# A change to a kernel

A Trainium2 kernel in raw Bass. Each change is traced through the code before it is run; then its result is given, and at the end why.

## The inputs

From the reference program:

~~~python
D_MODEL = 1024
BATCH = 1
SEQ = 512
DEPTH = 2
GRID_W = 64
CTX_LEN = 256
EPS = 1e-6
N_MOD = 6
POOL_GROUPS = 4
POOL_GDIM = D_MODEL // 16
POOL_DIM = POOL_GROUPS * POOL_GDIM
POOL_WINDOWS = (2, 4, 8, 16)
SSD_HEADS = 4
SSD_HEAD_DIM = 64
SSD_INNER = SSD_HEADS * SSD_HEAD_DIM
SSD_GROUPS = 2
SSD_STATE = 64
SSD_CONV = 5
SSD_CHUNK = 128
SSD_DIRS = 2
SSD_XBC = SSD_INNER + 2 * SSD_GROUPS * SSD_STATE
SSD_PROJ = SSD_INNER + SSD_XBC + SSD_DIRS * SSD_HEADS
ATTN_HEADS = 4
ATTN_KV_HEADS = 2
HEAD_DIM = 128
ATTN_REP = ATTN_HEADS // ATTN_KV_HEADS
ATTN_DIM = ATTN_HEADS * HEAD_DIM
KV_DIM = ATTN_KV_HEADS * HEAD_DIM
ATTN_PROJ = ATTN_DIM + 2 * KV_DIM
Q_BLOCK = 128
ROPE_THETA = 10000.0
D_MIX = POOL_DIM + SSD_INNER + ATTN_DIM
D_IN = POOL_DIM + SSD_PROJ + ATTN_PROJ
D_FF = -(-(8 * D_MODEL) // (3 * 256)) * 256
kernel_name = 'hybrid_pool_ssd_gqa_dit_block'
_drawn_inputs = setup_inputs
def setup_inputs(seed: int = 0) -> dict:
    key = jax.random.key(seed)
    ks = jax.random.split(key, 24)
    f32 = jnp.float32
    def nrm(k, shape, scale):
        return jax.random.normal(k, shape, f32) * scale
    dt0 = jnp.exp(jax.random.uniform(ks[13], (DEPTH, SSD_DIRS, SSD_HEADS), f32, math.log(1e-3), math.log(1e-1)))
    return {
        'x': nrm(ks[0], (BATCH, SEQ, D_MODEL), 1.0),
        'c': nrm(ks[1], (BATCH, D_MODEL), 1.0),
        'ctx': nrm(ks[2], (BATCH, CTX_LEN, D_MODEL), 1.0),
        'c_ctx': nrm(ks[3], (D_MODEL,), 1.0),
        'norm1_w': 1.0 + nrm(ks[4], (DEPTH, D_MODEL), 0.05),
        'norm2_w': 1.0 + nrm(ks[5], (DEPTH, D_MODEL), 0.05),
        'w_mod': nrm(ks[6], (DEPTH, D_MODEL, N_MOD * D_MODEL), 0.5 * D_MODEL ** -0.5),
        'b_mod': nrm(ks[7], (DEPTH, N_MOD * D_MODEL), 0.02),
        'w_in': nrm(ks[8], (DEPTH, D_MODEL, D_IN), D_MODEL ** -0.5),
        'pool_w': nrm(ks[9], (DEPTH, POOL_GROUPS, POOL_GDIM, POOL_GDIM), POOL_GDIM ** -0.5),
        'pool_scale': 1.0 + nrm(ks[10], (DEPTH, POOL_DIM), 0.1),
        'conv_w': nrm(ks[11], (DEPTH, SSD_CONV, SSD_XBC), SSD_CONV ** -0.5),
        'conv_b': nrm(ks[12], (DEPTH, SSD_XBC), 0.02),
        'dt_bias': dt0 + jnp.log(-jnp.expm1(-dt0)),
        'a_log': jnp.log(jax.random.uniform(ks[14], (DEPTH, SSD_DIRS, SSD_HEADS), f32, 1.0, 16.0)),
        'd_skip': 1.0 + nrm(ks[15], (DEPTH, SSD_DIRS, SSD_HEADS), 0.1),
        'ssd_norm_w': 1.0 + nrm(ks[16], (DEPTH, SSD_INNER), 0.05),
        'q_norm_w': 1.0 + nrm(ks[17], (DEPTH, HEAD_DIM), 0.05),
        'k_norm_w': 1.0 + nrm(ks[18], (DEPTH, HEAD_DIM), 0.05),
        'w_out': nrm(ks[19], (DEPTH, D_MIX, D_MODEL), D_MIX ** -0.5),
        'w1': nrm(ks[20], (DEPTH, D_MODEL, D_FF), D_MODEL ** -0.5),
        'w3': nrm(ks[21], (DEPTH, D_MODEL, D_FF), D_MODEL ** -0.5),
        'w2': nrm(ks[22], (DEPTH, D_FF, D_MODEL), D_FF ** -0.5),
    }
def setup_inputs(seed=0):
    import zlib
    import numpy as np
    out = dict(_drawn_inputs(seed))
    spreads = {}
    factors = {'ctx': 4.852,
     'norm1_w': 3.055,
     'pool_scale': 2.761,
     'conv_b': 8.0,
     'd_skip': 8.0,
     'ssd_norm_w': 5.096,
     'q_norm_w': 8.0,
     'k_norm_w': 8.0}
    for name, (base, spread) in spreads.items():
        noise = np.random.default_rng([zlib.crc32(name.encode()), seed]).standard_normal(out[name].shape)
        drawn = base * np.exp(spread * noise) if base else spread * noise
        out[name] = jnp.asarray(drawn.astype(out[name].dtype))
    for name, factor in factors.items():
        out[name] = (out[name] * factor).astype(out[name].dtype)
    return out
~~~

## The kernel

This version passes the check below. Parts that the changes do not touch are left out, as marked.

~~~python
from contextlib import ExitStack
import numpy as np
import concourse.bass as bass
from concourse import mybir
ALU = mybir.AluOpType
ACT = mybir.ActivationFunctionType
F32 = mybir.dt.float32
F32R = mybir.dt.float32r
AX_X = mybir.AxisListType.X
P = 128
D = 1024
KC = D // P
CTX, SEQ = 256, 512
T = CTX + SEQ
TT = T // P
DEPTH = 2
EPS = 1e-6
GRID_W = 64
N_MOD = 6
POOL_DIM = 256
SSD_INNER = 256
HEADS = 4
HD_SSD = 64
DIRS = 2
ATT_HEADS, KV_HEADS, HEAD_DIM = 4, 2, 128
D_FF = 2816
OFF_POOL, OFF_Z, OFF_XBC, OFF_TOK = 0, 256, 512, 1024
N_DT = DIRS * HEADS
D_IN = OFF_TOK + N_DT + ATT_HEADS * HEAD_DIM + 2 * KV_HEADS * HEAD_DIM
PAD = 8
PW = PAD + CTX + 2 * PAD + SEQ + PAD
PC0, PL0 = PAD, PAD + CTX + 2 * PAD
POOL_WINDOWS = (2, 4, 8, 16)
N_FEAT = 8
N_TOK = 8
N_OUT = 8
FF_BLOCKS = (8, 8, 6)
N_TILES = N_FEAT + N_TOK + N_OUT + sum(2 * f + KC for f in FF_BLOCKS)
WT = 4 * 264
FEAT_COLS = (0, 128, 512, 640, 768, 896, 256, 384)
V_BMOD, V_N1, V_N2, V_PS, V_CB, V_CW, V_SN, V_C = 0, 48, 56, 64, 66, 70, 90, 92
N_VEC = (V_C + 2 * KC, V_C)
UNITS = ATT_HEADS * (SEQ // P + 1)
TR_A = 2 + 1 + KV_HEADS + ATT_HEADS + UNITS
TR_B = TR_A - ATT_HEADS
STATES = DIRS * (TT - 1)
INCS = dict(
    sq_ready=KC, acc_ready=KC - 2, ss_ready=1, root_ready=1, rstd_ready=1, t_ready=KC, h_hi_ready=KC,
    h_lo_ready=KC, xbc_ready=5, pads_zero=8, count_used=2, pooled_ready=2, qksq_ready=3, qkss_ready=3,
    qkrt_ready=3, qkn_ready=3, rope_s_ready=6, qk_ready=3, dt_in=1, dt_exp=2, a_ready=1, cs_pe=1, cs_ready=3,
    ws_ready=1, trA=TR_A, trA_out=TR_A, trB=TR_B, trB_out=TR_B, xw_ready=STATES, st_pe=STATES, st_ready=STATES,
    pm_pe=2, pm_out=2, s_ready=UNITS, max_ready=UNITS, exp_ready=UNITS, p_ready=UNITS, pv_pe=UNITS,
    pv_out=2 * ATT_HEADS, g_pe=TT, cb_pe=2 * TT, gm_ready=2 * TT, d_ready=TT, d_back_ready=TT, ecum_ready=2 * TT,
    e_ready=2 * TT, w_ready=TT, w_back_ready=TT, cdec_ready=2 * TT, xdt_ready=2 * TT, y_pe=TT, y_out=2 * TT, gz_ready=2,
    gsq_ready=2, gss_pe=4, gss_out=4, groot_ready=1, gn_done=6, m_hi_ready=KC, m_lo_ready=KC,
)
def shape_constants():
    j = np.arange(P)
    ident = np.eye(P)
# ... lines 60 to 63 left out
    ones = np.ones((P, P))
# ... lines 65 to 71 left out
    rc = np.tile(rc.reshape(SEQ // P, P, 1, HEAD_DIM).transpose(1, 0, 2, 3), (1, 1, 2, 1)).reshape(P, -1)
    rs = np.tile(rs.reshape(SEQ // P, P, 1, HEAD_DIM).transpose(1, 0, 2, 3), (1, 1, 2, 1)).reshape(P, -1)
# ... lines 74 to 84 left out
    def __init__(self, sem):
        self.sem, self.n, self.i, self.per, self.base = sem, 0, None, 0, 0
    def loop(self, i, per):
        self.i, self.per, self.base = i, per, self.n
    def end(self, count):
        assert self.n - self.base == self.per, (self.n - self.base, self.per)
        self.n, self.i = self.base + self.per * count, None
    def mark(self, ins):
        ins.then_inc(self.sem, 1)
        self.n += 1
        return self.n if self.i is None else self.i * self.per + self.n
def hybrid_kernel(nc, x, c, ctx, c_ctx, norm1_w, norm2_w, w_mod, b_mod, w_in, pool_w, pool_scale, conv_w,
                  conv_b, dt_bias, a_log, d_skip, ssd_norm_w, q_norm_w, k_norm_w, w_out, w1, w3, w2,
                  table, count, out):
    with ExitStack() as stack:
        usable = nc.sbuf_usable_end - nc.sbuf_base - 64
        stack.enter_context(nc.sbuf_tensor("arena", [P, usable // 4], F32))
# ... lines 102 to 104 left out
        def put(name, shape, dt=F32, at=None):
            size = 4 * int(np.prod(shape[1:]))
            if at is None:
                at, place[0] = place[0], place[0] + (size + 31) // 32 * 32
            assert at + size <= nc.sbuf_usable_end, (name, at, size)
            return nc.alloc_sbuf_tensor_at(name, shape, dt, offset=at)
        x_res = put("x_res", [P, KC, T])
# ... lines 112 to 120 left out
        ident, tri_le, tri_ge, tri_gt, tri_lt, ones = (tab[:, i * P:(i + 1) * P] for i in range(6))
# ... lines 122 to 133 left out
        eps = put("eps", [P, 1])
# ... lines 135 to 159 left out
        END = place[0]
# ... lines 161 to 170 left out
        w3_lo = [put("w3_lo0", [P, WT], F32R, at=G0 + 4 * WT), put("w3_lo1", [P, WT], F32R, at=G0 + 48 * T + 4 * WT)]
        g_hi = put("g_hi", [P, 8 * T], F32R, at=G0)
        g_lo = put("g_lo", [P, 8 * T], F32R, at=G0 + 32 * T)
        silu_a = put("silu_a", [P, T], at=G0 + 64 * T)
        g_f = put("g_f", [P, 2, T], at=G0 + 68 * T)
        N0 = END - 24 * T
        assert N0 >= G0 + 48 * T and N0 >= X0
        sq = put("sq", [P, 2, T], at=N0)
        sq_acc = put("sq_acc", [P, T], at=N0 + 8 * T)
        rstd = put("rstd", [P, T], at=N0 + 12 * T)
        nrm = put("nrm", [P, 2, T], at=N0 + 16 * T)
        assert G0 + 76 * T <= END
        x_in = put("x_in", [P, TT, D], at=G0)
        vrows = [put(f"vrows{l}", [P, P], at=G0 + 4 * TT * D + 512 * l) for l in range(DEPTH)]
        x_out = put("x_out", [P, KC, SEQ // P, P], at=H0)
        p_T = put("p_T", [P, 2, TT, P], at=H0)
        k_T = put("k_T", [P, KV_HEADS, T], at=H0 + 12288)
        q_T = put("q_T", [P, 2, T], at=H0 + 18432)
        S0 = H0 + 24576
# ... lines 190 to 198 left out
        banks = stack.enter_context(nc.psum_tensor("banks", [P, 8, 512], F32))
        flat = banks[:, :, :].rearrange("p b n -> p (b n)")
        def sem(name):
            return stack.enter_context(nc.semaphore(name))
# ... lines 203 to 215 left out
            sem(n) for n in ("mod_used", "rows_ready", "rows_T", "mods_ready", "gain_ready"))
        zeroed, vec_T, vec_ready, cond_ready = (sem(n) for n in ("zeroed", "vec_T", "vec_ready", "cond_ready"))
        xT_pe, xT_a, xT_b, small_act, small_ready = (
            sem(n) for n in ("xT_pe", "xT_a", "xT_b", "small_act", "small_ready"))
        s_dve, s_act, s_pool = sem("dve_order"), sem("act_order"), sem("pool_order")
        sq_ready = sem("sq_ready")
        acc_ready = sem("acc_ready")
        ss_ready = sem("ss_ready")
        root_ready = sem("root_ready")
        rstd_ready = sem("rstd_ready")
        t_ready = sem("t_ready")
        h_hi_ready = sem("h_hi_ready")
        h_lo_ready = sem("h_lo_ready")
        xbc_ready = sem("xbc_ready")
        pads_zero = sem("pads_zero")
        count_used = sem("count_used")
        pooled_ready = sem("pooled_ready")
        qksq_ready = sem("qksq_ready")
        qkss_ready = sem("qkss_ready")
# ... lines 235 to 269 left out
        m_hi_ready, m_lo_ready = sem("m_hi_ready"), sem("m_lo_ready")
        o_pe = sem("o_pe")
        out_ready = sem("out_ready")
        def lat0(l, after_mixers=True):
            return CTX if l == DEPTH - 1 else 0
        def spans(l):
            return [(CTX, T)] if l == DEPTH - 1 else [(0, CTX), (CTX, T)]
        def bank_of(p, a, b):
            return flat[:, 1024 * p + 256 + a:1024 * p + 256 + b]
        def tr_bank(k):
            return 2 if k % 2 == 0 or k >= 5 else 0
        tile_base = [l * N_TILES for l in range(DEPTH)]
        up_base, down_base = [], []
        for l in range(DEPTH):
            n = tile_base[l] + N_FEAT + N_TOK + N_OUT
            ub, db = [], []
            for f in FF_BLOCKS:
                ub.append(n)
                db.append(n + 2 * f)
# ... lines 289 to 291 left out
        def pair_use(n):
            l, k = n // N_TILES, n % N_TILES
            return (l * (N_TILES - N_TOK) + (k if k < N_FEAT else k - N_TOK)) // 2 if not (
                N_FEAT <= k < N_FEAT + N_TOK) else (l * (N_TILES - N_TOK) + N_FEAT) // 2
        STEPS_AT = (3, 3, 2, 0)
        def part_base(l, part):
            return (l * N_MOD + part) * KC
# ... lines 299 to 349 left out
        def score_bank(u, two_buffers):
            return 4 if u >= two_buffers and (u - two_buffers) % 2 == 0 else 0
        block = stack.enter_context(nc.Block())
        @block.sync
        def _(sp):
            def vector_rows(l):
                for dst, n, src in (
                    (V_BMOD, 48, b_mod[l].rearrange("(r p) -> r p", p=P)), (V_N1, 8, norm1_w[l].rearrange("(r p) -> r p", p=P)),
                    (V_N2, 8, norm2_w[l].rearrange("(r p) -> r p", p=P)), (V_PS, 2, pool_scale[l].rearrange("(r p) -> r p", p=P)),
                    (V_CB, 4, conv_b[l].rearrange("(r p) -> r p", p=P)), (V_CW, 20, conv_w[l].rearrange("k (r p) -> (k r) p", p=P)),
                    (V_SN, 2, ssd_norm_w[l].rearrange("(r p) -> r p", p=P)),
                ):
                    sp.dma_start(vrows[l][dst:dst + n, :], src).then_inc(vrows_landed[l], 16)
                if l == 0:
                    sp.dma_start(vrows[0][V_C:V_C + 8, :], c[0].rearrange("(r p) -> r p", p=P)).then_inc(vrows_landed[0], 16)
                    sp.dma_start(vrows[0][V_C + 8:V_C + 16, :], c_ctx.rearrange("(r p) -> r p", p=P)).then_inc(vrows_landed[0], 16)
            def load_mod(l, part, kc, slot, used):
                if used is not None:
                    sp.wait_ge(mod_used, used)
                sp.dma_start(mod_ring[slot][:, :], w_mod[l, kc * P:(kc + 1) * P, bass.ds(part * D, D)]).then_inc(mod_landed[slot], 16)
            def load_tile(slot, need_lo, src, n_k, width):
                if need_lo is not None:
                    sp.wait_ge(lo_ready, need_lo)
                dst = raw[slot][:, 0:n_k * width].rearrange("p (k n) -> p k n", k=n_k)
                sp.dma_start(dst, src).then_inc(raw_landed[slot], 16)
            def cols(w, l, col, width=P, k0=0, n_k=KC):
                return w[l].rearrange("(k p) n -> p k n", p=P)[:, k0:k0 + n_k, bass.ds(col, width)]
            def small_parameters():
                def bcast(dst, src):
                    sp.dma_start(dst, src.partition_broadcast(P)).then_inc(small_landed, 16)
                sp.wait_ge(zeroed, 6 + DEPTH)
                for l in range(DEPTH):
# ... lines 382 to 386 left out
                    for half in range(2):
                        for ft in range(2):
                            sp.dma_start(pool_bd[l][64 * half:64 * half + 64, ft, 64 * half:64 * half + 64],
                                         pool_w[l, 2 * ft + half]).then_inc(small_landed, 16)
            sp.dma_start(ident, table[:, 0:P]).then_inc(ident_landed, 16)
            vector_rows(0)
            for s in range(2 * KC):
# ... lines 394 to 429 left out
                    def up(i, with_mod, first):
                        for j in range(4):
                            load_tile(j, i * 4 + (nb + j - 3), cols((w1, w3)[j % 2], l, i * (2 * P) + (f0 + j // 2) * P), KC, P)
                            for s in range(STEPS_AT[j] if with_mod else 0):
                                k = sum(STEPS_AT[:j]) + s
                                load_mod(l + 1, i, k, k % 4, i * KC + (part_base(l + 1, 0) + k - 3))
# ... lines 436 to 460 left out
        def _(pool):
            own = OwnOrder(s_pool)
            def link(ins):
                pool.wait_ge(s_pool, own.mark(ins))
            pool.memset(mod_rows[:, :], 0.0).then_inc(zeroed, 1)
            pool.memset(eps[:, :], EPS).then_inc(zeroed, 1)
            for s in range(4):
                pool.memset(raw[s][:, D:WT], 0.0).then_inc(zeroed, 1)
            for l in range(DEPTH):
                pool.memset(pool_bd[l][:, :, :], 0.0).then_inc(zeroed, 1)
            def sum_squares(n, r0):
                for j in range(1, KC - 1):
                    pool.wait_ge(sq_ready, n * INCS["sq_ready"] + j + 1)
                    if j > 1:
                        pool.wait_ge(acc_ready, n * INCS["acc_ready"] + j - 1)
                    in0 = sq[:, 0, r0:T] if j == 1 else sq_acc[:, r0:T]
                    pool.tensor_tensor(sq_acc[:, r0:T], in0, sq[:, j % 2, r0:T], ALU.add).then_inc(acc_ready, 1)
            for l in range(DEPTH):
                r0 = lat0(l)
# ... lines 480 to 492 left out
                for ft in range(2):
# ... lines 494 to 505 left out
                    link(pool.tensor_tensor(win_a[0:64, w0:w1_], win_a[0:64, w0:w1_], inv_n[0:64, w0:w1_], ALU.mult))
                    pool.tensor_tensor(win_a[64:P, w0:w1_], win_b[64:P, w0:w1_], inv_n[64:P, w0:w1_], ALU.mult).then_inc(count_used, 1)
                    pool.wait_ge(count_used, l * INCS["count_used"] + ft + 1)
                    pool.tensor_tensor(u[:, w0:w1_], win_a[:, w0:w1_], u[:, w0:w1_], ALU.subtract).then_inc(pooled_ready, 1)
# ... lines 510 to 559 left out
        def _(act):
            own = OwnOrder(s_act)
            def link(ins):
                act.wait_ge(s_act, own.mark(ins))
            act.wait_ge(vrows_landed[0], 16 * 9)
            def load_tokens(t):
                src = ctx[0, t * P:(t + 1) * P, :] if t < CTX // P else x[0, (t - CTX // P) * P:(t - CTX // P + 1) * P, :]
                act.dma_start(x_in[:, t, :], src).then_inc(x_landed[t], 16)
            for t in range(2):
                load_tokens(t)
            def vectors(l):
                act.wait_ge(vec_T, l + 1)
                n = N_VEC[l]
                act.activation(vecs[l][:, 0:n], banks[:, 4 + l, 0:n], ACT.Copy).then_inc(vec_ready, 1)
            def split_hi(n, i4=0):
                act.wait_ge(raw_landed[n % 4], i4 * 4 + 16 * (n // 4 + 1))
                if n >= 2:
                    act.wait_ge(tile_done, i4 + (n - 1))
                act.activation(w_hi[n % 2][:, :], raw[n % 4][:, :], ACT.Copy).then_inc(hi_ready, 1)
            def split_third_hi(n, which):
                act.wait_ge(raw_landed[n % 4], 16 * (n // 4 + 1))
                act.activation(w3_hi[which][:, :], raw[n % 4][:, :], ACT.Copy).then_inc(hi_ready, 1)
            def mod_rows_out(q):
                act.wait_ge(mod_used, KC * (q + 1))
                if q:
                    act.wait_ge(rows_T, q)
                for g in range(4):
                    act.activation(mod_rows[32 * g:32 * g + 2, :], banks[32 * g:32 * g + 2, 7, 0:256], ACT.Copy).then_inc(rows_ready, 1)
            def square_chunk(n, j, r0):
                if j >= 2:
                    act.wait_ge(acc_ready, n * INCS["acc_ready"] + max(1, j - 2))
                act.activation(sq[:, j % 2, r0:T], x_res[:, j, r0:T], ACT.Square).then_inc(sq_ready, 1)
            def mean_root(n, r0):
                act.wait_ge(ss_ready, n * INCS["ss_ready"] + 1)
                act.activation(rstd[:, r0:T], bank_of(2, r0, T), ACT.Sqrt, bias=eps[:, 0:1], scale=1.0 / D).then_inc(root_ready, 1)
            def norm(l, which, sp_, next_tile):
                n = 2 * l + which
                r0 = sp_[0][0]
                if n:
                    split_hi(next_tile + 1)
                    mean_root(n, r0)
                act.wait_ge(gain_ready, n + 1)
                for j in range(KC):
                    act.wait_ge(t_ready, n * INCS["t_ready"] + j + 1)
                    for a, b in sp_:
                        g = 0 if a == CTX else 1
                        m = own.mark(act.activation(nrm[:, j % 2, a:b], nrm[:, j % 2, a:b], ACT.Identity,
                                                    bias=mods[l][:, 3 * which, g, j:j + 1], scale=gain[l][:, which, g, j:j + 1]))
                    act.wait_ge(s_act, m)
                    act.activation(h_hi[:, j, r0:T], nrm[:, j % 2, r0:T], ACT.Copy).then_inc(h_hi_ready, 1)
                split_third_hi(next_tile + 2, which)
            act.wait_ge(zeroed, 6 + DEPTH)
# ... lines 612 to 630 left out
            for l in range(DEPTH):
# ... lines 632 to 637 left out
                def silu_xbc(k):
                    act.wait_ge(pair_free[k % 2], pair_use(base + 2 + k) + 1)
                    acc = conv_acc[:, k % 2, :]
                    if k < 2:
                        act.activation(x_T[:, k, :], acc, ACT.Silu).then_inc(xbc_ready, 1)
                    elif k == 2:
                        act.activation(b_T[:, :], acc, ACT.Silu).then_inc(xbc_ready, 1)
                    else:
                        act.activation(c_T[0:64, 0, :], conv_acc[0:64, k % 2, :], ACT.Silu).then_inc(xbc_ready, 1)
                        act.activation(c_T[64:P, 1, :], conv_acc[64:P, k % 2, :], ACT.Silu).then_inc(xbc_ready, 1)
                for n in range(N_FEAT):
                    N = base + n
                    if n >= 2:
                        split_hi(N + 1)
                    if n < 2:
                        act.wait_ge(tile_done, N + 1)
                        if l < DEPTH - 1:
                            act.activation(pool_u[:, n, PC0:PC0 + CTX], bank_of(n % 2, 0, CTX), ACT.Copy)
                        act.activation(pool_u[:, n, PL0:PL0 + SEQ], bank_of(n % 2, CTX, T), ACT.Copy).then_inc(pair_free[n % 2], 1)
                    if 3 <= n <= 6:
                        silu_xbc(n - 3)
# ... lines 659 to 668 left out
                    if n >= 6:
                        act.wait_ge(tile_done, N + 1)
                        act.activation(silu_z[:, n - 6, r0:T], bank_of(n % 2, r0, T), ACT.Silu).then_inc(pair_free[n % 2], 1)
                for n in range(N_TOK):
                    N = base + N_FEAT + n
# ... lines 674 to 677 left out
                    if n % 2 == 0:
                        if 1 <= b:
                            act.wait_ge(qkss_ready, l * INCS["qkss_ready"] + b)
                            act.activation(qk_rt[:, b - 1, :], qk_ss[:, b - 1, :], ACT.Sqrt, bias=eps[:, 0:1],
                                           scale=1.0 / HEAD_DIM).then_inc(qkrt_ready, 1)
                        continue
                    for t in range(TT):
# ... lines 685 to 699 left out
                    if b == 1:
                        act.wait_ge(dt_in, l * INCS["dt_in"] + 1)
                        act.activation(dt_n[:, :, :], dt_n[:, :, :], ACT.Exp).then_inc(dt_exp, 1)
                        act.wait_ge(dt_exp, l * INCS["dt_exp"] + 1)
                        act.activation(dt_n[:, :, :], dt_n[:, :, :], ACT.Ln, bias=ones[:, 0:1]).then_inc(dt_exp, 1)
                ev, units, two_buffers = mixer_events(l)
                nA = n_pv = n_y = n_gs = 0
                job_of = {}
                for e in ev:
                    if e[0] == "tr":
# ... lines 710 to 717 left out
                        else:
                            act.activation(q_T[:, e[2] % 2, CTX:T], src, ACT.Copy, scale=float(HEAD_DIM) ** -0.5).then_inc(trA_out, 1)
                        nA += 1
                    elif e[0] == "cs":
# ... lines 722 to 762 left out
                    elif e[0] == "ssd":
# ... lines 764 to 775 left out
                        act.wait_ge(d_back_ready, l * INCS["d_back_ready"] + n_y + 1)
                        act.activation(e_in[:, 1, :, :], e_in[:, 1, :, :], ACT.Exp, scale=-1.0).then_inc(e_ready, 1)
                        n_y += 1
                    elif e[0] == "gz":
# ... lines 780 to 788 left out
                    elif e[0] == "gr":
                        act.wait_ge(gss_out, l * INCS["gss_out"] + n_gs)
                        act.activation(gn_r[:, :, r0:T], gn_r[:, :, r0:T], ACT.Sqrt, bias=eps[:, 0:1], scale=1.0 / P).then_inc(groot_ready, 1)
                act.wait_ge(gn_done, l * INCS["gn_done"] + 2 * (T - r0) // 256)
                act.wait_ge(pv_out, l * INCS["pv_out"] + n_pv)
# ... lines 794 to 800 left out
                for b, nf in enumerate(FF_BLOCKS):
                    nb = up_base[l][b]
                    gb = (l * sum(FF_BLOCKS) + sum(FF_BLOCKS[:b]))
                    def up(i, first=False, mod_part=None):
                        for j in range(4):
                            if not first or j >= 2:
# ... lines 807 to 810 left out
                            if j % 2 == 0:
                                act.wait_ge(tile_done, i * 4 + (nb + j + 1))
                                act.activation(silu_a[:, r0:T], bank_of(0, r0, T), ACT.Silu).then_inc(pair_free[0], 1)
                            else:
                                f = j // 2
# ... lines 816 to 828 left out
                    def out_chunk(j):
                        act.wait_ge(o_pe, j + 1)
                        act.activation(x_out[:, j, :, :], banks[:, 4 + j % 2, :].rearrange("p (t n) -> p t n", n=P), ACT.Copy)\
                            .then_inc(out_ready, 1)
                    for n in range(KC):
                        N = down_base[l][b] + n
# ... lines 835 to 844 left out
        def _(dve):
            own = OwnOrder(s_dve)
            def link(ins):
                dve.wait_ge(s_dve, own.mark(ins))
            def as_f32(ap):
                return ap.bitcast(F32)
            def split_lo(n, i4=0):
                dve.wait_ge(hi_ready, i4 + (n + 1))
                dve.tensor_tensor(w_lo[n % 2][:, :], raw[n % 4][:, :], as_f32(w_hi[n % 2][:, :]), ALU.subtract).then_inc(lo_ready, 1)
            def split_third_lo(n, which):
                dve.wait_ge(hi_ready, n + 1)
                dve.tensor_tensor(w3_lo[which][:, :], raw[n % 4][:, :], as_f32(w3_hi[which][:, :]), ALU.subtract).then_inc(lo_ready, 1)
            def mod_bias(l, part):
                q = l * N_MOD + part
                dve.wait_ge(rows_T, q + 1)
                for t in range(2):
                    rows = banks[:, 6, P * t:P * t + P].rearrange("p (g r) -> p r g", g=4)[:, 0:2, :]
                    v0 = V_BMOD + KC * part + t
                    bias = vecs[l][:, v0:v0 + 7:2].unsqueeze(1).to_broadcast([P, 2, 4])
                    dve.tensor_tensor(mods[l][:, part, :, t:KC:2], rows, bias, ALU.add).then_inc(mods_ready, 1)
            def make_gain(l, which):
                dve.wait_ge(mods_ready, 2 * (l * N_MOD + 2 + 3 * which))
                v0 = (V_N1, V_N2)[which]
                dve.scalar_tensor_tensor(gain[l][:, which, :, :], mods[l][:, 1 + 3 * which, :, :], 1.0,
                                         vecs[l][:, v0:v0 + KC].unsqueeze(1).to_broadcast([P, 2, KC]),
                                         ALU.add, ALU.mult).then_inc(gain_ready, 1)
            def root_inverse(n, r0):
                dve.wait_ge(root_ready, n * INCS["root_ready"] + 1)
                dve.reciprocal(rstd[:, r0:T], rstd[:, r0:T]).then_inc(rstd_ready, 1)
                dve.wait_ge(rstd_ready, n * INCS["rstd_ready"] + 1)
            def norm(l, which, sp_, next_tile):
                n = 2 * l + which
                r0 = sp_[0][0]
                if n:
                    split_lo(next_tile + 1)
                    root_inverse(n, r0)
                def low(j):
                    dve.wait_ge(h_hi_ready, n * INCS["h_hi_ready"] + j + 1)
                    dve.tensor_tensor(h_lo[:, j, r0:T], nrm[:, j % 2, r0:T], as_f32(h_hi[:, j, r0:T]), ALU.subtract)\
                        .then_inc(h_lo_ready, 1)
                for j in range(KC):
                    if j >= 2:
                        low(j - 2)
                        dve.wait_ge(h_lo_ready, n * KC + j - 1)
                    dve.tensor_tensor(nrm[:, j % 2, r0:T], x_res[:, j, r0:T], rstd[:, r0:T], ALU.mult).then_inc(t_ready, 1)
                low(KC - 2)
                low(KC - 1)
                split_third_lo(next_tile + 2, which)
            def gated_add(l, part, j, n, sp_):
                dve.wait_ge(tile_done, n + 1)
                for k, (a, b) in enumerate(sp_):
                    g = 0 if a == CTX else 1
                    ins = dve.scalar_tensor_tensor(x_res[:, j, a:b], bank_of(n % 2, a, b), mods[l][:, part, g, j:j + 1],
                                                   x_res[:, j, a:b], ALU.mult, ALU.add)
                    if k == len(sp_) - 1:
                        ins.then_inc(pair_free[n % 2], 1)
# ... lines 901 to 905 left out
            for j in range(1, KC - 1):
                dve.wait_ge(sq_ready, j + 1)
                if j > 1:
                    dve.wait_ge(acc_ready, j - 1)
                dve.tensor_tensor(sq_acc[:, :], sq[:, 0, :] if j == 1 else sq_acc[:, :], sq[:, j % 2, :], ALU.add).then_inc(acc_ready, 1)
                if j == 1:
                    mod_bias(0, 0)
# ... lines 913 to 917 left out
            for l in range(DEPTH):
# ... lines 919 to 922 left out
                def conv(k):
                    N = base + 2 + k
# ... lines 925 to 929 left out
                    def w(tap):
                        c0 = V_CW + 4 * tap + k
                        return vecs[l][:, c0:c0 + 1]
# ... lines 933 to 947 left out
                for n in range(N_FEAT):
# ... lines 949 to 954 left out
                    if n == 6 and l == 0:
                        dve.wait_ge(small_act, DEPTH)
                        for k in range(DEPTH):
                            dve.tensor_scalar(neg_a[k][:, :], neg_a[k][:, :], -1.0, None, ALU.mult).then_inc(small_ready, 1)
                            for half in range(2):
                                rows = slice(64 * half, 64 * half + 64)
                                dve.tensor_tensor(skip[k][rows, :], skip2[k][rows, half:HEADS:2],
                                                  skip2[k][rows, HEADS + half:2 * HEADS:2], ALU.add).then_inc(small_ready, 1)
                def reduce_heads(b):
                    dve.wait_ge(qksq_ready, l * INCS["qksq_ready"] + b + 1)
                    dve.tensor_reduce(qk_ss[:, b, :], qk_sq[:, :, :], AX_X, ALU.add).then_inc(qkss_ready, 1)
                def scale_heads(b):
                    dve.wait_ge(qkrt_ready, l * INCS["qkrt_ready"] + b + 1)
                    link(dve.reciprocal(qk_rt[:, b, :], qk_rt[:, b, :]))
                    for t in range(TT):
                        for h in range(2):
                            v = qk[:, b, t, P * h:P * h + P]
                            ins = dve.scalar_tensor_tensor(v, v, qk_rt[:, b, 2 * t + h:2 * t + h + 1], qk_w[l][:, b // 2, :],
                                                           ALU.mult, ALU.mult)
                    ins.then_inc(qkn_ready, 1)
                def rotate(b):
                    dve.wait_ge(rope_s_ready, l * INCS["rope_s_ready"] + 2 * b + 2)
                    v = qk[:, b, 2:TT, :].rearrange("p t n -> p (t n)")
                    link(dve.tensor_tensor(v, v, rope_c, ALU.mult))
                    dve.tensor_tensor(v, v, rope_t[:, :], ALU.add).then_inc(qk_ready, 1)
                for n in range(N_TOK):
# ... lines 981 to 993 left out
                    if n == 5:
                        dve.wait_ge(dt_exp, l * INCS["dt_exp"] + 2)
                        link(dve.tensor_tensor(dts[:, :, :], dt_m[:, :, :], dt_n[:, :, :], ALU.add))
                        dve.tensor_tensor(a_tok[:, :, :], dts[:, :, :], neg_a[l][:, :].unsqueeze(1).to_broadcast([P, TT, N_DT]),
                                          ALU.mult).then_inc(a_ready, 1)
                    if n >= 2 and n % 2 == 0:
                        reduce_heads(n // 2 - 1)
# ... lines 1001 to 1008 left out
                def scale_probs(u, t):
                    dve.wait_ge(exp_ready, l * INCS["exp_ready"] + u + 1)
                    if t < 0:
                        link(dve.reciprocal(p_inv[:, u % 2, 0:2], p_sum[:, u % 2, 0:2]))
                        for q in range(2):
                            v = probs[:, u % 3, 256 * q:256 * q + 256]
                            ins = dve.tensor_scalar(v, v, p_inv[:, u % 2, q:q + 1], None, ALU.mult)
                        ins.then_inc(p_ready, 1)
                    else:
                        link(dve.reciprocal(p_inv[:, u % 2, 0:1], p_sum[:, u % 2, 0:1]))
                        v = probs[:, u % 3, :]
                        dve.tensor_scalar(v, v, p_inv[:, u % 2, 0:1], None, ALU.mult).then_inc(p_ready, 1)
                def y_evac(cc, k):
                    dve.wait_ge(y_pe, l * INCS["y_pe"] + k + 1)
                    for ft in range(2):
                        dve.scalar_tensor_tensor(mix[:, 2 + ft, cc * P:(cc + 1) * P], x_T[:, ft, cc * P:(cc + 1) * P],
                                                 skip[l][:, ft:ft + 1], banks[:, 6, ft * P:(ft + 1) * P],
                                                 ALU.mult, ALU.add).then_inc(y_out, 1)
                for e in ev:
# ... lines 1028 to 1066 left out
                    elif e[0] == "S":
# ... lines 1068 to 1073 left out
                        if t < 0:
                            dve.tensor_reduce(neg_max[:, u % 2, 0:2], banks[:, sb, :].rearrange("p (q n) -> p q n", q=2), AX_X,
                                              ALU.max, negate=True).then_inc(max_ready, 1)
                        else:
                            dve.tensor_reduce(neg_max[:, u % 2, 0:1], flat[:, 512 * sb:512 * sb + T], AX_X, ALU.max, negate=True).then_inc(max_ready, 1)
                    elif e[0] == "trP":
                        u, (h, t) = e[1], e[2]
# ... lines 1081 to 1090 left out
                    elif e[0] == "ssd":
# ... lines 1092 to 1098 left out
                        for d, tri in ((0, tri_le), (1, tri_ge)):
                            dve.tensor_tensor(g_mask[:, d, :, :], banks[:, 6, 256:512].rearrange("p (g s) -> p g s", g=2),
                                              tri.unsqueeze(1).to_broadcast([P, 2, P]), ALU.mult).then_inc(gm_ready, 1)
                        n_y += 1
                    elif e[0] == "ssd_y":
# ... lines 1104 to 1109 left out
                    elif e[0] == "gz":
                        dve.wait_ge(y_out, l * INCS["y_out"] + 2 * n_y)
                        v = mix[:, 2 + e[1], r0:T]
                        dve.tensor_tensor(v, v, silu_z[:, e[1], r0:T], ALU.mult).then_inc(gz_ready, 1)
                    elif e[0] == "gi":
                        ft, a = e[1], e[2]
# ... lines 1116 to 1123 left out
                for n in range(N_OUT):
                    N = base + N_FEAT + N_TOK + n
# ... lines 1126 to 1128 left out
                for b, nf in enumerate(FF_BLOCKS):
                    nb = up_base[l][b]
                    gb = l * sum(FF_BLOCKS) + sum(FF_BLOCKS[:b])
                    def up(i, first=False):
                        m = pair_use(nb)
                        def g_low(f):
                            dve.wait_ge(g_hi_ready, i * 2 + (gb + f + 1))
                            at = bass.ds(i * (2 * T) + f * T + r0, T - r0)
                            dve.tensor_tensor(g_lo[:, at], g_f[:, f, r0:T], as_f32(g_hi[:, at]), ALU.subtract).then_inc(g_lo_ready, 1)
# ... lines 1138 to 1161 left out
                    for n in range(KC):
                        N = down_base[l][b] + n
# ... lines 1164 to 1167 left out
        def _(pe):
            def mod_step(l, part, kc, i=0):
                q = l * N_MOD + part
                s = q * KC + kc
                if kc == 0:
                    if q > 0 or i > 0:
                        pe.wait_ge(rows_ready, i * 4 + 4 * q)
                pe.wait_ge(mod_landed[kc % 4], i * 32 + 16 * (s // 4 + 1))
                for g in range(4):
                    ins = pe.matmul(banks[32 * g:32 * g + 2, 7, 0:256], cond[:, :, kc], mod_ring[kc % 4][:, 256 * g:256 * g + 256],
                                    start=(kc == 0), stop=(kc == KC - 1))
                ins.then_inc(mod_used, 1)
            def mod_turn(l, part, i=0):
                q = l * N_MOD + part
                pe.wait_ge(rows_ready, i * 4 + 4 * (q + 1))
                if q > 0 or i > 0:
                    pe.wait_ge(mods_ready, i * 2 + 2 * q)
                for t in range(2):
                    ins = pe.transpose(banks[:, 6, P * t:P * t + P], mod_rows[:, P * t:P * t + P], ident)
                ins.then_inc(rows_T, 1)
            def sum_over_features(n, sp_):
                pe.wait_ge(acc_ready, n * INCS["acc_ready"] + KC - 2)
                for a, b in sp_:
                    pe.matmul(bank_of(2, a, b), ones, sq_acc[:, a:b], start=True, stop=False)
                pe.wait_ge(sq_ready, n * INCS["sq_ready"] + KC)
                for a, b in sp_:
                    ins = pe.matmul(bank_of(2, a, b), ones, sq[:, (KC - 1) % 2, a:b], start=False, stop=True)
                ins.then_inc(ss_ready, 1)
            def dense(n, x_hi, x_lo, n_k, sp_, i=0, chunk_ready=None, third=None):
                dense_tiles((n,), x_hi, x_lo, n_k, (sp_,), i, chunk_ready, third)
            def dense_tiles(tiles, x_hi, x_lo, n_k, spans_, i=0, chunk_ready=None, third=None):
                for n in tiles:
                    pe.wait_ge(lo_ready, i * 4 + (n + 1))
                    if pair_use(n) > 0 or i > 0:
                        pe.wait_ge(pair_free[n % 2], i * 2 + pair_use(n))
                for k in range(n_k):
                    if chunk_ready is not None:
                        pe.wait_ge(chunk_ready[0], chunk_ready[1] + k + 1)
                    w = slice(k * P, (k + 1) * P)
                    for n, sp_ in zip(tiles, spans_):
                        p = n % 2
                        hi, lo = (w_hi[p], w_lo[p]) if third is None else (w3_hi[third], w3_lo[third])
                        for q, (ws, xs) in enumerate(((hi, x_hi), (hi, x_lo), (lo, x_hi))):
                            for a, b in sp_:
                                ins = pe.matmul(bank_of(p, a, b), ws[:, w], xs(k, a, b), start=(k == 0 and q == 0),
                                                stop=(k == n_k - 1 and q == 2))
                        if k == n_k - 1:
                            ins.then_inc(tile_done, 1)
            def h_of(t):
                return lambda k, a, b: t[:, k, a:b]
            def g_of(t):
                return lambda k, a, b: t[:, k * T + a:k * T + b]
            def mod_steps(j, l, part, i=0):
                for s in range(STEPS_AT[j]):
                    mod_step(l, part, sum(STEPS_AT[:j]) + s, i)
            def vectors(l):
                pe.wait_ge(vrows_landed[l], 16 * (9 if l == 0 else 7))
                pe.transpose(banks[:, 4 + l, 0:N_VEC[l]], vrows[l][0:N_VEC[l], :], ident[0:N_VEC[l], 0:N_VEC[l]]).then_inc(vec_T, 1)
            pe.wait_ge(ident_landed, 16)
            vectors(0)
# ... lines 1228 to 1249 left out
            for l in range(DEPTH):
                base = tile_base[l]
                sp_ = spans(l)
                both = [(0, CTX), (CTX, T)]
                pe.wait_ge(mods_ready, 2 * (l * N_MOD + 2))
                if l:
                    sum_over_features(2 * l, both)
                if l:
                    mod_steps(0, l, 2)
                dense_tiles((base, base + 1), h_of(h_hi), h_of(h_lo), KC, (sp_, sp_), chunk_ready=(h_lo_ready, 2 * l * KC))
                if l == 0:
                    mod_steps(0, l, 2)
                for n in range(2, N_FEAT):
                    dense(base + n, h_of(h_hi), h_of(h_lo), KC, both if n < 6 else sp_, third=0 if n == 2 else None)
                    mod_steps(n - 1 if n < 4 else n % 4, l, 2 + n // 4)
                    if n % 4 == 3:
                        mod_turn(l, 2 + n // 4)
                    if n == 3 and l == 0:
                        vectors(1)
# ... lines 1269 to 1319 left out
                for e in ev:
# ... lines 1321 to 1332 left out
                    elif e[0] == "cs":
                        pe.wait_ge(a_ready, l * INCS["a_ready"] + 1)
                        pe.wait_ge(mods_ready, 2 * (l + 1) * N_MOD)
                        for col, tri, d in ((0, tri_le, 0), (24, tri_ge, 1), (48, tri_gt, 0), (72, tri_lt, 1)):
                            pe.matmul(banks[:, 7, col:col + 24], tri, a_tok[:, :, 4 * d:4 * d + 4], start=True, stop=True)
                        pe.matmul(banks[:, 7, 96:144], ones, a_tok[:, :, :], start=True, stop=True).then_inc(cs_pe, 1)
                    elif e[0] == "pool":
                        pe.wait_ge(cs_ready, l * INCS["cs_ready"] + 3)
# ... lines 1341 to 1396 left out
                    elif e[0] == "ssd":
# ... lines 1398 to 1410 left out
                        pe.matmul(banks[:, 6, 256:512].rearrange("p (g s) -> p g s", g=2), b_T[:, cc * P:(cc + 1) * P],
                                  c_T[:, :, cc * P:(cc + 1) * P], start=True, stop=True).then_inc(g_pe, 1)
                        n_y += 1
                    elif e[0] == "ssd_y":
# ... lines 1415 to 1425 left out
                    elif e[0] == "gs":
# ... lines 1427 to 1430 left out
                        else:
                            pe.wait_ge(y_out, l * INCS["y_out"] + 2 * n_y)
                        pe.matmul(banks[:, 6, 0:b - a], ones, gn_sq[:, a:b], start=True, stop=True).then_inc(gss_pe, 1)
                        n_gs += 1
                for n in range(0, N_OUT, 4):
                    for j in range(4):
                        dense(base + N_FEAT + N_TOK + n + j, h_of(h_hi), h_of(h_lo), KC, sp_,
                              chunk_ready=(m_lo_ready, l * KC) if n + j == 0 else None)
                sum_over_features(2 * l + 1, sp_)
                for b, nf in enumerate(FF_BLOCKS):
                    nb = up_base[l][b]
                    def up(i, with_mod=False, first=False):
                        if first:
                            if with_mod:
                                mod_steps(0, l + 1, 0, i)
                            dense_tiles((nb, nb + 1), h_of(h_hi), h_of(h_lo), KC, (sp_, sp_), i, (h_lo_ready, (2 * l + 1) * KC))
                        for j in range(2 if first else 0, 4):
                            dense(nb + j, h_of(h_hi), h_of(h_lo), KC, sp_, i, third=1 if first and j == 2 else None)
                            if with_mod:
                                mod_steps(j - 1 if first else j, l + 1, 0, i)
                        if with_mod:
                            mod_turn(l + 1, 0, i)
                    at = 0
                    if b == 0:
                        up(0, l < DEPTH - 1, True)
# ... lines 1456 to 1463 left out
                        def transpose_out(j):
                            n = down_base[l][b] + j
                            pe.wait_ge(pair_free[n % 2], pair_use(n) + 1)
                            if j >= 2:
                                pe.wait_ge(out_ready, j - 1)
                            for t in range(SEQ // P):
                                ins = pe.transpose(banks[:, 4 + j % 2, t * P:(t + 1) * P], x_res[:, j, CTX + t * P:CTX + (t + 1) * P], ident)
                            ins.then_inc(o_pe, 1)
# ... lines 1472 to 1480 left out
_INS = ['x', 'c', 'ctx', 'c_ctx', 'norm1_w', 'norm2_w', 'w_mod', 'b_mod', 'w_in', 'pool_w', 'pool_scale', 'conv_w', 'conv_b',
        'dt_bias', 'a_log', 'd_skip', 'ssd_norm_w', 'q_norm_w', 'k_norm_w', 'w_out', 'w1', 'w3', 'w2']
_OUTS = [((1, SEQ, D), 'float32')]
def kernel(**inputs):
# ... lines 1485 to 1491 left out
    for name, a in [(n, inputs[n]) for n in _INS] + [("table", table), ("count", count)]:
        a = _np.ascontiguousarray(a)
        arrays[f"in_{name}_dram"] = a
        args.append(nc.dram_tensor(f"in_{name}_dram", a.shape, _mybir.dt.from_np(a.dtype), kind="ExternalInput").ap())
    for i, (shape, dtype) in enumerate(_OUTS):
        dt = _mybir.dt.from_np(_np.dtype(dtype))
        args.append(nc.dram_tensor(f"out_{i}_dram", shape, dt, kind="ExternalOutput").ap())
# ... lines 1499 to 1503 left out
~~~

## The check

Each version is built for the chip and then run in the instruction-level simulator with its race detector on. The run must end, and the outputs must be finite and agree with the reference within bounds. A version can fail by a data race, a semaphore race, a deadlock, NaN or inf, wrong values, a read of memory that it has not written, or a refusal by the build. The simulator fills memory that was never written with NaN and refuses most reads of bytes that still belong to an earlier tile. The race detector takes semaphore waits and drains, with what follows from them, as order. Queue order serves between TensorE's matmuls and transposes, except in the row-tile case below; on another engine it does not order a compute instruction's write after an earlier compute instruction's read, whatever the distance. It also counts as data races, when nothing orders them, two engines on one PSUM bank and 32-partition quadrant, reads included; two matmuls from different row tiles of one tiling mode into one bank and quadrant; and two Pool instructions in which different Q7 cores both read or both write the same 16 partitions, the cores being counted from each operand's start partition. A wait on an engine's compute instruction covers its earlier compute instructions. Most reads of SBUF or PSUM bytes last written under another tensor's name are refused, padding included.

## Change 1, to the kernel above

~~~diff
--- before.py
+++ after.py
@@ -45,7 +45,7 @@
 TR_B = TR_A - ATT_HEADS
 STATES = DIRS * (TT - 1)
 INCS = dict(
-    sq_ready=KC, acc_ready=KC - 2, ss_ready=1, root_ready=1, rstd_ready=1, t_ready=KC, h_hi_ready=KC,
+    sq_ready=KC, acc_ready=KC - 2, ss_ready=1, root_ready=1, rstd_ready=1, rstd_pe=1, t_ready=KC, h_hi_ready=KC,
     h_lo_ready=KC, xbc_ready=5, pads_zero=8, count_used=2, pooled_ready=2, qksq_ready=3, qkss_ready=3,
     qkrt_ready=3, qkn_ready=3, rope_s_ready=6, qk_ready=3, dt_in=1, dt_exp=2, a_ready=1, cs_pe=1, cs_ready=3,
     ws_ready=1, trA=TR_A, trA_out=TR_A, trB=TR_B, trB_out=TR_B, xw_ready=STATES, st_pe=STATES, st_ready=STATES,
@@ -177,7 +177,7 @@
         assert N0 >= G0 + 48 * T and N0 >= X0
         sq = put("sq", [P, 2, T], at=N0)
         sq_acc = put("sq_acc", [P, T], at=N0 + 8 * T)
-        rstd = put("rstd", [P, T], at=N0 + 12 * T)
+        rstd = put("rstd", [P, T // 4], at=N0 + 12 * T)
         nrm = put("nrm", [P, 2, T], at=N0 + 16 * T)
         assert G0 + 76 * T <= END
         x_in = put("x_in", [P, TT, D], at=G0)
@@ -222,7 +222,7 @@
         acc_ready = sem("acc_ready")
         ss_ready = sem("ss_ready")
         root_ready = sem("root_ready")
-        rstd_ready = sem("rstd_ready")
+        rstd_ready, rstd_pe = sem("rstd_ready"), sem("rstd_pe")
         t_ready = sem("t_ready")
         h_hi_ready = sem("h_hi_ready")
         h_lo_ready = sem("h_lo_ready")
@@ -276,6 +276,8 @@
             return [(CTX, T)] if l == DEPTH - 1 else [(0, CTX), (CTX, T)]
         def bank_of(p, a, b):
             return flat[:, 1024 * p + 256 + a:1024 * p + 256 + b]
+        def rstd_view(r0):
+            return banks[:, 4:6, 0:(T - r0) // 2]
         def tr_bank(k):
             return 2 if k % 2 == 0 or k >= 5 else 0
         tile_base = [l * N_TILES for l in range(DEPTH)]
@@ -591,7 +593,7 @@
                 act.activation(sq[:, j % 2, r0:T], x_res[:, j, r0:T], ACT.Square).then_inc(sq_ready, 1)
             def mean_root(n, r0):
                 act.wait_ge(ss_ready, n * INCS["ss_ready"] + 1)
-                act.activation(rstd[:, r0:T], bank_of(2, r0, T), ACT.Sqrt, bias=eps[:, 0:1], scale=1.0 / D).then_inc(root_ready, 1)
+                act.activation(rstd[:, 0:(T - r0) // 4], banks[:, 5, 0:(T - r0) // 4], ACT.Sqrt, bias=eps[:, 0:1], scale=1.0 / D).then_inc(root_ready, 1)
             def norm(l, which, sp_, next_tile):
                 n = 2 * l + which
                 r0 = sp_[0][0]
@@ -870,14 +872,15 @@
                                          ALU.add, ALU.mult).then_inc(gain_ready, 1)
             def root_inverse(n, r0):
                 dve.wait_ge(root_ready, n * INCS["root_ready"] + 1)
-                dve.reciprocal(rstd[:, r0:T], rstd[:, r0:T]).then_inc(rstd_ready, 1)
-                dve.wait_ge(rstd_ready, n * INCS["rstd_ready"] + 1)
+                w = (T - r0) // 4
+                dve.reciprocal(rstd[:, 0:w], rstd[:, 0:w]).then_inc(rstd_ready, 1)
             def norm(l, which, sp_, next_tile):
                 n = 2 * l + which
                 r0 = sp_[0][0]
                 if n:
                     split_lo(next_tile + 1)
                     root_inverse(n, r0)
+                dve.wait_ge(rstd_pe, n * INCS["rstd_pe"] + 1)
                 def low(j):
                     dve.wait_ge(h_hi_ready, n * INCS["h_hi_ready"] + j + 1)
                     dve.tensor_tensor(h_lo[:, j, r0:T], nrm[:, j % 2, r0:T], as_f32(h_hi[:, j, r0:T]), ALU.subtract)\
@@ -886,7 +889,8 @@
                     if j >= 2:
                         low(j - 2)
                         dve.wait_ge(h_lo_ready, n * KC + j - 1)
-                    dve.tensor_tensor(nrm[:, j % 2, r0:T], x_res[:, j, r0:T], rstd[:, r0:T], ALU.mult).then_inc(t_ready, 1)
+                    dve.tensor_tensor(nrm[:, j % 2, r0:T].rearrange("p (b n) -> p b n", b=2),
+                                      x_res[:, j, r0:T].rearrange("p (b n) -> p b n", b=2), rstd_view(r0), ALU.mult).then_inc(t_ready, 1)
                 low(KC - 2)
                 low(KC - 1)
                 split_third_lo(next_tile + 2, which)
@@ -1186,13 +1190,23 @@
                     ins = pe.transpose(banks[:, 6, P * t:P * t + P], mod_rows[:, P * t:P * t + P], ident)
                 ins.then_inc(rows_T, 1)
             def sum_over_features(n, sp_):
+                r0 = sp_[0][0]
+                w = (T - r0) // 4
                 pe.wait_ge(acc_ready, n * INCS["acc_ready"] + KC - 2)
-                for a, b in sp_:
-                    pe.matmul(bank_of(2, a, b), ones, sq_acc[:, a:b], start=True, stop=False)
+                for g in range(4):
+                    pe.matmul(banks[32 * g:32 * g + 32, 5, 0:w], ones[:, 0:32], sq_acc[:, r0 + g * w:r0 + g * w + w], start=True, stop=False)
                 pe.wait_ge(sq_ready, n * INCS["sq_ready"] + KC)
-                for a, b in sp_:
-                    ins = pe.matmul(bank_of(2, a, b), ones, sq[:, (KC - 1) % 2, a:b], start=False, stop=True)
+                for g in range(4):
+                    ins = pe.matmul(banks[32 * g:32 * g + 32, 5, 0:w], ones[:, 0:32], sq[:, (KC - 1) % 2, r0 + g * w:r0 + g * w + w],
+                                    start=False, stop=True)
                 ins.then_inc(ss_ready, 1)
+            def spread_rstd(n, r0):
+                w = (T - r0) // 4
+                pe.wait_ge(rstd_ready, n * INCS["rstd_ready"] + 1)
+                for g in range(4):
+                    ins = pe.matmul(banks[:, 4 + g // 2, (g % 2) * w:(g % 2) * w + w], ident[:, 32 * g:32 * g + 1].to_broadcast([P, P]),
+                                    rstd[:, 0:w], start=True, stop=True)
+                ins.then_inc(rstd_pe, 1)
             def dense(n, x_hi, x_lo, n_k, sp_, i=0, chunk_ready=None, third=None):
                 dense_tiles((n,), x_hi, x_lo, n_k, (sp_,), i, chunk_ready, third)
             def dense_tiles(tiles, x_hi, x_lo, n_k, spans_, i=0, chunk_ready=None, third=None):
@@ -1256,6 +1270,7 @@
                     sum_over_features(2 * l, both)
                 if l:
                     mod_steps(0, l, 2)
+                spread_rstd(2 * l, 0)
                 dense_tiles((base, base + 1), h_of(h_hi), h_of(h_lo), KC, (sp_, sp_), chunk_ready=(h_lo_ready, 2 * l * KC))
                 if l == 0:
                     mod_steps(0, l, 2)
@@ -1443,6 +1458,7 @@
                         if first:
                             if with_mod:
                                 mod_steps(0, l + 1, 0, i)
+                            spread_rstd(2 * l + 1, sp_[0][0])
                             dense_tiles((nb, nb + 1), h_of(h_hi), h_of(h_lo), KC, (sp_, sp_), i, (h_lo_ready, (2 * l + 1) * KC))
                         for j in range(2 if first else 0, 4):
                             dense(nb + j, h_of(h_hi), h_of(h_lo), KC, sp_, i, third=1 if first and j == 2 else None)
~~~

### Trace

1. Hunks in order.
   - `INCS` gains `rstd_pe=1`.
   - `rstd` shrinks from [128, 768] to [128, 192] at the same offset N0 + 12T.
   - A semaphore `rstd_pe` is made.
   - `rstd_view(r0)` names banks 4 and 5, columns 0:(T-r0)/2.
   - `mean_root` (ACT) reads bank 5, columns 0:w, with w = (T-r0)/4, and writes `rstd[:, 0:w]`.
   - `root_inverse` (DVE) inverts `rstd[:, 0:w]` and loses its own `rstd_ready` wait.
   - DVE `norm` waits for `rstd_pe` and multiplies by the PSUM view.
   - `sum_over_features` (PE) becomes four 32-row products into bank 5.
   - `spread_rstd` (PE) writes banks 4 and 5 from `rstd`, and is called before both `dense_tiles` calls on norm output.

2. Shapes. For n = 0, 1, 2, r0 = 0 and w = 192; for n = 3, r0 = 256 and w = 128. `sum_over_features` puts tokens r0+g*w to r0+g*w+w on partitions 32g to 32g+31 of bank 5. For n = 0 these are 0:192, 192:384, 384:576 and 576:768, and for n = 3 they are 256:384, 384:512, 512:640 and 640:768. All tokens are covered once. The four quadrants together write all 128 partitions, so the ACT read of `banks[:, 5, 0:w]` meets only written bytes.

3. Do the four `start=True` matmuls clear one another? The Trainium skill states that on trn2 the first-matmul flag clears a whole bank, but only on the 32-partition quadrants the output touches. Each g has its own quadrant. The second set with `start=False` then finds the bits of its own columns set and adds. No other PE matmul or transpose comes between the sets. `mod_step` already uses output starts 0, 32, 64 and 96 with K = 128. All four share the full row range, so no two row tiles meet; each output stays in one bank.

4. Values through the spread. The stationary operand is column 32g of the identity repeated 128 times, so out[m, n] = sum over k of ident[k, 32g] * rstd[k, n] = `rstd[32g, n]`. It goes to bank 4 + g//2 at column (g%2)*w. For n = 0: g = 0 to bank 4, 0:192; g = 1 to bank 4, 192:384; g = 2 and 3 likewise in bank 5. For n = 3 the pieces are 128 wide. The second `start=True` in a bank clears bits, not data, and nothing accumulates afterwards. The view's element (b, c) is token r0 + 2wb + c, which is what the "(b n)" rearrangement of `x_res[:, j, r0:T]` with b = 2 gives. The other 127 terms are zero times finite roots, so no NaN comes in.

5. Operand rules. The DVE multiply has one PSUM input, one SBUF input and an SBUF output; the two-PSUM-input limit is not met. The view steps 512 words between banks within a partition, as the passing `neg_max` read over `flat` also spans banks. The stationary operand has free step 0, which stays on its partition. The moving operand of 192 columns is fp32 like `ident`. The DVE reciprocal and ACT root are SBUF or PSUM to SBUF in fp32. Nothing illegal appears.

6. The removed wait: does anything on DVE still read `rstd` without it? The multiply now reads PSUM, and `dve.wait_ge(rstd_pe, n * INCS["rstd_pe"] + 1)` stands before the loop. `spread_rstd` waits for `rstd_ready` at n + 1, so the chain is DVE reciprocal, PE, DVE. The counts 1, 2, 3, 4 agree with four spreads: 2l and 2l+1 for l = 0, 1. For n = 0 the wait sits outside `if n:`, so it applies there too.

7. Bank 5 is used twice in one norm. PE sums, ACT reads it after `ss_ready`, ACT raises `root_ready`, DVE raises `rstd_ready`, and PE then overwrites bank 5 with g = 2 and 3. The ACT read is finished by that chain. `ss_ready` sits on the last PE matmul, and matmuls complete in program order, so all four quadrants are covered.

8. Bank 4 at n = 0: `vectors(0)` transposed into `banks[:, 4, 0:108]` and ACT copied it out. Can spread 0 overwrite early? It waits for a DVE reciprocal that follows ACT's `mean_root`. The lines placing the ACT calls of `vectors(0)` and `mean_root(0)` are left out. The old sum already wrote bank 4 still earlier on PE, and the spread comes after that place, so the change adds order here.

9. Readers of banks 4 and 5 on DVE against later PE writes. `dense_tiles` after each spread waits for `h_lo_ready` up to base + 8 at k = 7. The eighth increment is `low(7)`, issued after all eight multiplies, and a wait on it covers them. For l = 0, `vectors(1)` writes bank 5 at n == 3, two tiles later. Mixer banks, the next `sum_over_features` and `transpose_out` come later still. Between spread and `dense_tiles` PE does nothing else, and mod steps use bank 7. No conflict remains.

10. SBUF `rstd` as a new PE operand. The next ACT write in `mean_root(n + 1)` waits for `ss_ready` of n + 1, a later PE instruction, which covers the spread's read. Other tensors laid over these bytes were previously written after the DVE multiplies; those now follow `rstd_pe`, hence the PE read. All 128 partitions and columns 0:w are written under the name `rstd` by ACT and DVE before the read. No printed line uses the dropped columns.

11. Deadlock at l = 0. PE first waits for `mods_ready` ≥ 4, then spread. DVE's `low(0)` already needs ACT's `h_hi`, which needs `gain_ready`, so `mod_bias` for parts 0 and 1 and `make_gain` must precede the DVE norm. The new DVE wait therefore blocks nothing that PE waits for. The DVE call of `root_inverse(0)` is left out; it has to precede the norm, since the old multiply read its result.

12. Deadlock later. For l = 1, `sum_over_features(2, both)` and `mod_steps(0, 1, 2)` precede the spread, and those mod waits already stood before `dense_tiles`. DVE meets `split_lo(next_tile + 1)` and `root_inverse` before waiting for `rstd_pe`; neither needs a PE instruction placed after the spread, because the spread itself was preceded by all earlier tiles. At n = 1 and 3 the `first` branch is the same, with i = 0 and no repeated trip. `spread_rstd(2 * l, 0)` at l = 1 matches `both`, whose first start is 0.

13. Weighing. Sums, reciprocal, spread and view agree for w = 192 and w = 128, and each cross-engine edge has a wait. The riskiest new access is DVE's repeated read of banks 4 and 5, opened by `rstd_pe` and closed towards PE by `chunk_ready=(h_lo_ready, ...)`. Residual doubt lies in left-out lines that call these helpers for n = 0, and in the builder's view of the repeated stationary column. The forecast is that the version passes.

Verdict before the run: it passes the check (chance of passing: 88 in 100).

### Result

The version passed the check.

## Why change 1 passed

A near version failed with a data race:

~~~text
PsumBankConflict: PSUM bank conflict (core 0): PE WRITE(banks) and the earlier PE WRITE(banks) both use PSUM bank 4, partitions 0-31, and nothing orders them: the earlier instruction is PE instruction #126 and engine PE is only synchronized with PE instructions through #125. PSUM collision: two Tensor Engine matmuls from different row tiles (stationary operands at SBUF partitions 0 and 32, tiling mode 32x128) write the same PSUM bank quadrant (partitions 0-127 and 0-127) without ordering. The PE array runs different row tiles of one tiling mode concurrently; on trn2 this is NRT error 1004 (PSUM_COLLISION) at 4 or more fp32 columns per matmul and silently wrong sums at 1-2 columns.
[cut]
~~~

From that version to this one:

~~~diff
--- before.py
+++ after.py
@@ -1205,6 +1205,6 @@
                 pe.wait_ge(rstd_ready, n * INCS["rstd_ready"] + 1)
                 for g in range(4):
-                    ins = pe.matmul(banks[:, 4 + g // 2, (g % 2) * w:(g % 2) * w + w], ones[32 * g:32 * g + 1, :],
-                                    rstd[32 * g:32 * g + 1, 0:w], start=True, stop=True)
+                    ins = pe.matmul(banks[:, 4 + g // 2, (g % 2) * w:(g % 2) * w + w], ident[:, 32 * g:32 * g + 1].to_broadcast([P, P]),
+                                    rstd[:, 0:w], start=True, stop=True)
                 ins.then_inc(rstd_pe, 1)
             def dense(n, x_hi, x_lo, n_k, sp_, i=0, chunk_ready=None, third=None):
~~~

The easiest place to break is the pair of matmuls in `spread_rstd` that share a bank: g = 0 and 1 write bank 4, and g = 2 and 3 write bank 5. Each writes all 128 partitions, and only queue order stands between them.

That order serves between TensorE's matmuls and transposes except across row tiles of one tiling mode in one bank and quadrant. This exception comes from the stated check, and the Trainium skill's PSUM page says the same: software must order different row tiles that use one bank.

The near version took `ones[32 * g:32 * g + 1, :]` and `rstd[32 * g:32 * g + 1, 0:w]`, one row starting at partition 32g, so each g had its own row tile. Its message names stationary operands at SBUF partitions 0 and 32 and bank 4, which fits g = 0 and g = 1. Which of the four spreads it was is not printed; the first is likely.

Here `ident[:, 32 * g:32 * g + 1].to_broadcast([P, P])` with `rstd[:, 0:w]` contracts over all 128 partitions. There is one row position for every g, and the identity column picks row 32g by value. The four sums likewise use all 128 rows of `ones[:, 0:32]`, with one quadrant of bank 5 each. The simulator pass settles nothing about the chip, which was not run.

The trace in hindsight. Step 4 is the nearest to deciding it: it reads the stationary operand as a full identity column repeated 128 times. The trace never asks the row-tile question for `spread_rstd`, though; step 3 asks it only for the four sums ("no two row tiles meet"), so the main risk is closed by the shapes quoted and not by an argument. 

Steps 8 and 11 rested on left-out lines: the n = 0 calls of `mean_root` and `root_inverse`, and ACT's call of `vectors(0)`. The result settles, for this check, the doubt about those calls and about the builder's handling of the repeated stationary column.

To carry over. When several matmuls write one PSUM bank and quadrant with nothing but queue order between them, check where each stationary operand starts and how many rows it spans: slices at 32g are different row tiles, which queue order does not cover within one tiling mode, while a full 128-row operand that selects by value is not.
